# A change to a kernel

A Trainium2 kernel in Tile for eight cores. Each change is traced through the code before it is run; then its result is given, and at the end why.

## The inputs

From the reference program:

~~~python
D_MODEL = 1024
BATCH = 1
SEQ = 1024
DEPTH = 1
PLE_DIM = 256
ATTN_HEADS = 8
ATTN_KV_HEADS = 2
ATTN_HEAD_DIM = 64
ATTN_GROUPS = ATTN_HEADS // ATTN_KV_HEADS
WINDOW = 128
ATTN_BLOCK = 128
ROPE_THETA = 10000.0
DN_HEADS = 4
DN_HEAD_DIM = 128
DN_CONV = 4
DN_CHUNK = 64
D_FF = 4 * D_MODEL
EPS = 1e-6
ATTN_Q = ATTN_HEADS * ATTN_HEAD_DIM
ATTN_KV = ATTN_KV_HEADS * ATTN_HEAD_DIM
DN_W = DN_HEADS * DN_HEAD_DIM
MIX_WIDTH = ATTN_Q + DN_W
SPLIT_SIZES = (ATTN_Q, ATTN_KV, ATTN_KV, DN_W, DN_W, DN_W, DN_W, DN_HEADS, DN_HEADS)
D_IN = sum(SPLIT_SIZES)
CONV_CH = 3 * DN_W
kernel_name = "hybrid_swa_sink_gated_deltanet_block"
_drawn_inputs = setup_float32
def setup_float32(seed: int = 0) -> dict:
    key = jax.random.key(0)
    ks = jax.random.split(key, 20)
    f32 = jnp.float32
    nrm = lambda k, shape, s: jax.random.normal(k, shape, f32) * s
    gain = lambda k, shape: 1.0 + 0.02 * jax.random.normal(k, shape, f32)
    dt = jnp.exp(jax.random.uniform(ks[6], (DEPTH, DN_HEADS), f32, np.log(1e-3), np.log(1e-1)))
    return {
        "x": nrm(ks[0], (BATCH, SEQ, D_MODEL), 1.0),
        "p": nrm(ks[1], (DEPTH, BATCH, SEQ, PLE_DIM), 1.0),
        "norm_mix": gain(ks[2], (DEPTH, D_MODEL)),
        "w_in": nrm(ks[3], (DEPTH, D_MODEL, D_IN), D_MODEL ** -0.5),
        "conv_w": nrm(ks[4], (DEPTH, DN_CONV, CONV_CH), DN_CONV ** -0.5),
        "a_log": jnp.log(jax.random.uniform(ks[5], (DEPTH, DN_HEADS), f32, 1.0, 16.0)),
        "dt_bias": dt + jnp.log(-jnp.expm1(-dt)),
        "dn_norm": gain(ks[7], (DEPTH, DN_HEAD_DIM)),
        "sinks": nrm(ks[8], (DEPTH, ATTN_HEADS), 0.5),
        "w_o": nrm(ks[9], (DEPTH, MIX_WIDTH, D_MODEL), MIX_WIDTH ** -0.5),
        "norm_mlp": gain(ks[10], (DEPTH, D_MODEL)),
        "w_up": nrm(ks[11], (DEPTH, D_MODEL, D_FF), D_MODEL ** -0.5),
        "w_down": nrm(ks[12], (DEPTH, D_FF, D_MODEL), D_FF ** -0.5),
        "norm_ple": gain(ks[13], (DEPTH, D_MODEL)),
        "w_ple_gate": nrm(ks[14], (DEPTH, D_MODEL, D_MODEL), D_MODEL ** -0.5),
        "w_ple_proj": nrm(ks[15], (DEPTH, PLE_DIM, D_MODEL), PLE_DIM ** -0.5),
        "norm_final": gain(ks[16], (D_MODEL,)),
    }
def setup_float32(seed=0):
    import zlib
    import numpy as np
    out = dict(_drawn_inputs(seed))
    spreads = {}
    factors = {'norm_mix': 4.063,
     'dn_norm': 6.792,
     'sinks': 200.0,
     'norm_mlp': 11.824,
     'norm_ple': 200.0,
     'norm_final': 23.547,
     'p': 8.0,
     'w_ple_gate': 8.0,
     'w_ple_proj': 8.0}
    for name, (base, spread) in spreads.items():
        noise = np.random.default_rng([zlib.crc32(name.encode()), seed]).standard_normal(out[name].shape)
        drawn = base * np.exp(spread * noise) if base else spread * noise
        out[name] = __import__('jax').numpy.asarray(drawn.astype(out[name].dtype))
    for name, factor in factors.items():
        out[name] = (out[name] * factor).astype(out[name].dtype)
    return out
def setup_inputs():
    return {k: jnp.asarray(v).astype(jnp.bfloat16) for k, v in setup_float32(0).items()}
~~~

## The kernel

This version passes the check below. Parts that the changes do not touch are left out, as marked.

~~~python
import numpy as np
import ml_dtypes
from concourse import mybir, bass
from concourse.replica_groups import get_hbm_peer
BF = mybir.dt.bfloat16
F32 = mybir.dt.float32
ALU = mybir.AluOpType
ACTF = mybir.ActivationFunctionType
AX = mybir.AxisListType
EPS = 1e-6
def input_shard_spec():
    return {
        "p": (None, None, ("core_a", "core_b", "hbm"), None),
        "w_up": (None, None, "hbm"),
        "w_down": (None, "hbm", None),
    }
def _const_tables():
    r = np.arange(128)
    ident = np.eye(128)
    R = np.zeros((128, 128))
    for c in range(128):
        if c % 64 < 32:
# ... lines 23 to 27 left out
    for lev in range(7):
        n = 1 << lev
        M = ((r[:, None] // n) % 2 == 1) & (r[None, :] // n == r[:, None] // n - 1)
# ... lines 31 to 45 left out
def kernel(tc, ins, outs):
    nc = tc.nc
    out = outs[0]
    GROUPS = [list(range(8))]
# ... lines 50 to 54 left out
    with contextlib.ExitStack() as es:
        pool = es.enter_context(tc.sbuf_pool(name="main", bufs=1))
        wp = es.enter_context(tc.sbuf_pool(name="wstream", bufs=9))
        ps = es.enter_context(tc.psum_pool(name="ps", bufs=1))
        def sb(shape, dt, name, tag=None, bufs=None):
            if tag is None:
                return pool.tile(shape, dt, name=name)
            return pool.tile(shape, dt, name=name, tag=tag, bufs=bufs)
        def fA(name, n=512):
            return sb([128, n], F32, name, tag="fA", bufs=4)
        def fS(name, n=512):
            return sb([128, n], F32, name, tag="fS", bufs=3)
        def b1k(shape, name):
            return sb(shape, BF, name, tag="b1k", bufs=3)
        def bank(name, dt=F32, tag="A", bufs=None):
            bufs = {"A": 3, "B": 2, "S": 3}[tag]
            n = 512 if dt == F32 else 1024
            return ps.tile([128, n], dt, name=name, tag=tag, bufs=bufs)
        def flat(t):
            return t[:].rearrange("p h c -> p (h c)")
        x_d = ins["x"]
        w_in = ins["w_in"]
        V_, A_, P_, T_ = nc.vector, nc.scalar, nc.gpsimd, nc.tensor
        def wtile(name):
            return wp.tile([128, 8, 512], BF, name=name, tag="w")
# ... lines 80 to 87 left out
        for i in range(8):
            T_.matmul(pwarm[:], lhsT=Xl[0][:, 0, :], rhs=flat(Xl[0]), start=True, stop=True)
        com = sb([128, 11 * 128], BF, "com")
        A_.dma_start(out=com[:, 0:128], in_=common_d[:, 0:128])
        A_.dma_start(out=rows[0:8, :], in_=ins["norm_mix"][0, :].rearrange("(k p) -> k p", p=128))
        A_.dma_start(out=rows[8:56, :], in_=ins["conv_w"][0, :, :].rearrange("j (t p) -> (j t) p", p=128))
        dnb = sb([128, 1], BF, "dnb")
        P_.dma_start(out=dnb[:], in_=ins["dn_norm"][0, :].unsqueeze(1))
        sm = sb([128, 16], BF, "sm")
        A_.dma_start(out=com[:, 128:384], in_=common_d[:, 128:384])
        P_.dma_start(out=sm[:, 0:4], in_=ins["a_log"][0:1, :].broadcast_to([128, 4]))
        P_.dma_start(out=sm[:, 4:8], in_=ins["dt_bias"][0:1, :].broadcast_to([128, 4]))
        P_.dma_start(out=sm[:, 8:16], in_=ins["sinks"][0:1, :].broadcast_to([128, 8]))
        A_.preload_act_table_set("natural_log_exp_and_others")
        pid = nc.sync.partition_id()
        prev = (pid + 7) % 8
        x2 = sb([128, 2, 1024], BF, "x2")
        nc.sync.dma_start(out=x2[:, 1, :], in_=x_d[0, bass.ds(pid * 128, 128), :])
        nc.sync.dma_start(out=x2[:, 0, :], in_=x_d[0, bass.ds(prev * 128, 128), :])
        per = sb([128, 129], BF, "per")
        def wload(dst, lo, n, eng=nc.sync):
            eng.dma_start(out=dst, in_=w_in[0, :, lo : lo + n].rearrange("(k p) c -> p k c", p=128))
        wba = sb([128, 8, 8], BF, "wba")
        wk, wq, wv, wa, wkv, wz = [wtile(n) for n in ("wk", "wq", "wv", "wa", "wkv", "wz")]
        wload(wk[:, :, 0:256], 1280, 256)
        nc.sync.dma_start(out=per[:], in_=per_d[bass.ds(pid * 128, 128), :])
# ... lines 114 to 120 left out
        cs = sb([128, 2, 96], F32, "cs")
        nc.sync.dma_start(out=cs[:].rearrange("p b c -> p (b c)"), in_=cs_d[bass.ds(pid * 128, 128), :])
        wload(wz[:], 2304, 512)
        w_o = ins["w_o"]
        wo = []
        for i in range(2):
            t = wp.tile([128, 4, 1024], BF, name=f"wo{i}", tag="w")
            nc.sync.dma_start(out=t[:], in_=w_o[0, 512 * i : 512 * i + 512, :].rearrange("(t p) c -> p t c", p=128))
            wo.append(t)
        ident = com[:, 0:128]
        Rt = com[:, 128:256]
        triub = com[:, 256:384]
        ownm = com[:, 10 * 128 : 11 * 128]
        def lvl(l):
            return com[:, (3 + l) * 128 : (4 + l) * 128]
        ones = sb([128, 1], BF, "ones")
        V_.memset(ones[:], 1.0)
        onesf = sb([128, 128], F32, "onesf")
        V_.memset(onesf[:], 1.0)
        epst = sb([128, 1], F32, "epst")
        V_.memset(epst[:], EPS)
        nhalf = sb([128, 8], F32, "nhalf")
        V_.memset(nhalf[:], -0.5)
        LT = sb([128, 4, 128], BF, "LT", tag="tOn", bufs=8)
        On = [sb([128, 4, 128], BF, f"On{l}", tag="tOn", bufs=8) for l in range(7)]
        for l in range(2, 7):
            V_.memset(On[l][:], 0.0)
        pr = bank("rowsT", BF)
        T_.transpose(pr[:, 0:128], rows[:], ident)
        par = sb([128, 64], F32, "par")
        V_.tensor_copy(out=par[:], in_=pr[:, 0:64])
        gmix = par[:, 0:8]
        dnw = sb([128, 1], F32, "dnw")
        diag = sb([128, 48, 128], BF, "diag", tag="big12", bufs=1)
        def mkdiag(eng, base, tiles=range(4), after=None):
            for t in tiles:
                for j in range(4):
                  i = j * 12 + base + t
                  with tc.issue_after(after.ins) if after is not None else contextlib.nullcontext():
                    i_dg = eng.tensor_scalar(out=diag[:, i, :], in0=ident, scalar1=par[:, 8 + i : 9 + i], scalar2=0.5, op0=ALU.mult, op1=ALU.mult)
            return i_dg
        i_dgk = mkdiag(P_, 4)
        with tc.issue_after(i_dgk.ins):
            P_.tensor_copy(out=dnw[:], in_=dnb[:])
        uT = sb([128, 8, 256], BF, "uT", tag="u4", bufs=1)
        for i in range(2):
            xp = bank(f"xp1{i}", BF, tag="S")
            for k in range(4):
                T_.transpose(xp[:, k * 128 : (k + 1) * 128], x2[:, 1, (4 * i + k) * 128 : (4 * i + k + 1) * 128], ident)
            i_uto = V_.tensor_tensor(out=uT[:, 4 * i : 4 * i + 4, 128:256], in0=xp[:, 0:512].rearrange("p (k c) -> p k c", k=4),
                                     in1=gmix[:, 4 * i : 4 * i + 4].unsqueeze(2).broadcast_to([128, 4, 128]), op=ALU.mult)
        xp0 = bank("xp0", BF, tag="S")
        for k in range(8):
            T_.transpose(xp0[:, k * 128 : (k + 1) * 128], x2[:, 0, k * 128 : (k + 1) * 128], ident)
        with tc.issue_after(i_uto.ins):
            i_utp = V_.tensor_tensor(out=uT[:, :, 125:128], in0=xp0[:].rearrange("p (k c) -> p k c", k=8)[:, :, 125:128],
                                     in1=gmix.unsqueeze(2).broadcast_to([128, 8, 3]), op=ALU.mult)
        ssx = sb([128, 2], F32, "ssx")
        for blk in (1, 0):
            xsq = b1k([128, 1024], f"xsq{blk}")
            A_.activation(out=xsq[:], in_=x2[:, blk, :], func=ACTF.Square, scale=1.0 / 32, accum_out=ssx[:, blk : blk + 1])
        lnr = sb([128, 2], F32, "lnr")
        A_.activation(out=lnr[:], in_=ssx[:], func=ACTF.Ln, bias=epst[:])
        rs2 = sb([128, 2], F32, "rs2")
        i_rs2 = A_.activation(out=rs2[:], in_=lnr[:], func=ACTF.Exp, scale=-0.5)
        for k in range(6):
            with tc.issue_after(i_rs2.ins):
                i_u0c = A_.mul(out=uT[:, k, 0:125], in_=xp0[:, k * 128 : k * 128 + 125], mul=gmix[:, k : k + 1])
        flag = sb([128, 1], F32, "flag")
        with tc.issue_after(i_utp.ins):
            i_flag = V_.tensor_copy(out=flag[:], in_=per[:, 128:129])
        dgr = fA("dgr", 256)
        with tc.issue_after(i_flag.ins):
            V_.tensor_scalar(out=dgr[:, 0:128], in0=ident, scalar1=rs2[:, 0:1], scalar2=flag[:], op0=ALU.mult, op1=ALU.mult)
            i_dgr = V_.tensor_scalar(out=dgr[:, 128:256], in0=ident, scalar1=rs2[:, 1:2], scalar2=None, op0=ALU.mult)
        def dnproj_mm(nm, w, half, tag="B"):
            pp = bank(f"pp{nm}{half}", tag=tag)
            for tt in range(2):
                t = half * 2 + tt
                for k in range(8):
                    i_mm = T_.matmul(pp[:, tt * 131 : tt * 131 + 131], lhsT=w[:, k, t * 128 : (t + 1) * 128], rhs=uT[:, k, 125:256], start=k == 0, stop=k == 7)
            return pp, i_mm
        def dnproj_ev(xin, half, pp):
            return V_.tensor_tensor(out=xin[:, half * 2 : half * 2 + 2, 0:131], in0=pp[:, 0:262].rearrange("p (t c) -> p t c", t=2), in1=rb, op=ALU.mult)
        def dnproj(nm, w, after):
            xin = sb([128, 4, 132], BF, f"cin_{nm}")
            for half in range(2):
                with tc.issue_after(after.ins):
                    pp, i_mm = dnproj_mm(nm, w, half)
                dnproj_ev(xin, half, pp)
            return xin, i_mm
# ... lines 212 to 225 left out
        V_.tensor_copy(out=triuf[:], in_=triub)
# ... lines 227 to 234 left out
        A_.activation(out=ea[:], in_=sm[:, 0:4], func=ACTF.Exp)
        e1 = sb([128, 4], F32, "e1")
        A_.activation(out=e1[:], in_=ab[:], func=ACTF.Exp)
# ... lines 238 to 240 left out
        V_.scalar_tensor_tensor(out=spl[:], in0=ad[:], scalar=0.0, in1=l1[:], op0=ALU.max, op1=ALU.add)
        gt = sb([128, 4], F32, "gt")
        V_.scalar_tensor_tensor(out=gt[:], in0=spl[:], scalar=-1.0, in1=ea[:], op0=ALU.mult, op1=ALU.mult)
        rhalf = sb([128, 1], F32, "rhalf")
        V_.tensor_scalar(out=rhalf[:], in0=rown, scalar1=0.5, scalar2=None, op0=ALU.mult)
# ... lines 246 to 248 left out
        V_.tensor_scalar(out=beta[:], in0=beta[:], scalar1=0.5, scalar2=0.5, op0=ALU.mult, op1=ALU.add)
        gbx = sb([128, 4, 128], F32, "gbx", tag="fA", bufs=4)
        i_gbx = V_.tensor_copy(out=gbx[:], in_=gt[:].unsqueeze(2).broadcast_to([128, 4, 128]))
        def dnconv(nm, xin, base, tag="B"):
            a = sb([128, 4, 128], BF, f"act_{nm}")
            for half in range(2):
                pc = bank(f"pc{nm}{half}", tag=tag)
                for tt in range(2):
                    t = half * 2 + tt
                    for j in range(4):
                        i_pc = T_.matmul(pc[:, tt * 128 : (tt + 1) * 128], lhsT=diag[:, j * 12 + base + t, :], rhs=xin[:, t, j : j + 128], start=j == 0, stop=j == 3)
                th = fA(f"th_{nm}{half}", 256)
                with tc.issue_after(i_ln.ins):
                    A_.activation(out=th[:], in_=pc[:, 0:256], func=ACTF.Tanh)
                V_.scalar_tensor_tensor(out=flat(a)[:, half * 256 : half * 256 + 256], in0=th[:], scalar=1.0, in1=pc[:, 0:256], op0=ALU.add, op1=ALU.mult)
            return a, i_pc
# ... lines 265 to 272 left out
        V_.tensor_scalar(out=ngt[:], in0=pG[:, 0:4], scalar1=-1.0, scalar2=None, op0=ALU.mult)
        def sumsq(t, nm, after=None, after_a=None):
            p = bank(f"pss{nm}", tag="B")
            s2 = sb([128, 4, 128], BF, f"s2_{nm}", tag="s2", bufs=1)
            for half in range(2):
                sl = slice(half * 256, half * 256 + 256)
                with tc.issue_after(after_a.ins) if after_a is not None else contextlib.nullcontext():
                  i_s2 = A_.activation(out=flat(s2)[:, sl], in_=flat(t)[:, sl], func=ACTF.Square)
            for h in range(4):
              with tc.issue_after(after.ins) if after is not None else contextlib.nullcontext():
                T_.matmul(p[:, h : h + 1], lhsT=s2[:, h, :], rhs=ones[:], start=True, stop=True)
            se = sb([128, 4], F32, f"se_{nm}")
            V_.tensor_scalar(out=se[:], in0=p[:, 0:4], scalar1=EPS, scalar2=None, op0=ALU.add)
            return se, i_s2
# ... lines 287 to 291 left out
        D = sb([128, 4, 128], F32, "D", tag="f2", bufs=2)
# ... lines 293 to 300 left out
        V_.tensor_copy(out=glast[:], in_=pD[:].rearrange("p (h i) -> p h i", h=4)[:, :, 127])
        eG = sb([128, 4], F32, "eG")
        A_.activation(out=eG[:], in_=ngt[:], func=ACTF.Exp, scale=-1.0)
        dl = sb([128, 4], F32, "dl")
        A_.activation(out=dl[:], in_=glast[:], func=ACTF.Exp)
        kdl = sb([128, 4], F32, "kdl")
        V_.tensor_tensor(out=kdl[:], in0=glast[:], in1=ngt[:], op=ALU.add)
        A_.activation(out=kdl[:], in_=kdl[:], func=ACTF.Exp)
        r2 = sb([128, 4], F32, "r2")
        V_.reciprocal(out=r2[:], in_=se[:])
        rb2 = sb([128, 4], F32, "rb2")
        V_.tensor_tensor(out=rb2[:], in0=r2[:], in1=beta[:], op=ALU.mult)
        V = [sb([128, 2, 128], BF, f"V{c}") for c in range(2)]
        T = [sb([128, 2, 128], BF, f"T{c}") for c in range(2)]
# ... lines 315 to 344 left out
        for l in range(1, 7):
            n = 1 << l
            def blocks(ap, odd):
                return ap.rearrange("p (g two n) -> p g two n", two=2, n=n)[:, :, odd, :]
            for c in range(2):
                X = Xl[l - 1][:, 2 * c : 2 * c + 2, :]
# ... lines 351 to 373 left out
        mkdiag(V_, 8, after=i_gbx)
        mkdiag(V_, 0, after=i_gbx)
        rr = sb([128, 4], F32, "rr")
        P_.tensor_tensor(out=rr[:], in0=se[:], in1=nhalf[:, 0:4], op=ALU.pow)
# ... lines 378 to 383 left out
        def bc(t):
            return t[:, 0:4].unsqueeze(2).broadcast_to([128, 4, 128])
        def h4(p):
            return p[:, 0:512].rearrange("p (h c) -> p h c", h=4)
        pkt = bank("pkt", BF, tag="B")
        for h in range(4):
            T_.transpose(pkt[:, h * 128 : (h + 1) * 128], kT[:, h, :], ident)
        ktok = sb([128, 4, 128], BF, "ktok")
        A_.copy(out=flat(ktok), in_=pkt[:, 0:512])
        kg = sb([128, 4, 128], BF, "kg")
        for h in range(4):
            P_.tensor_scalar(out=kg[:, h, :], in0=ktok[:, h, :], scalar1=eG[:, h : h + 1], scalar2=-1.0, op0=ALU.mult, op1=ALU.mult)
        kd = sb([128, 4, 128], BF, "kd")
        for h in range(4):
            P_.tensor_scalar(out=kd[:, h, :], in0=ktok[:, h, :], scalar1=kds[:, h : h + 1], scalar2=1.0, op0=ALU.mult, op1=ALU.mult)
        vT, _ = dnconv("v", xin_v, 8)
        pvt = bank("pvt", BF, tag="B")
        for h in range(4):
            T_.transpose(pvt[:, h * 128 : (h + 1) * 128], vT[:, h, :], ident)
        vs = sb([128, 4, 128], BF, "vs")
        V_.tensor_tensor(out=vs[:], in0=pvt[:, 0:512].rearrange("p (h c) -> p h c", h=4), in1=bc(vsc), op=ALU.mult)
        dI = sb([128, 4, 128], BF, "dI")
        for h in range(4):
            P_.tensor_scalar(out=dI[:, h, :], in0=ident, scalar1=dl[:, h : h + 1], scalar2=1.0, op0=ALU.mult, op1=ALU.mult)
        wn = sb([128, 4, 128], BF, "wn")
        u = sb([128, 4, 128], BF, "u")
        ccin = sb([128, 4, 2, 192], BF, "ccin")
        for c in range(2):
            hs = slice(2 * c, 2 * c + 2)
            puw = bank(f"puw{c}")
            for i in range(2):
                T_.matmul(puw[:, i * 128 : (i + 1) * 128], lhsT=V[c][:, i, :], rhs=kg[:, 2 * c + i, :], start=True, stop=True)
            for i in range(2):
                T_.matmul(puw[:, 256 + i * 128 : 256 + (i + 1) * 128], lhsT=V[c][:, i, :], rhs=vs[:, 2 * c + i, :], start=True, stop=True)
            V_.tensor_copy(out=wn[:, hs, :], in_=puw[:, 0:256].rearrange("p (h c) -> p h c", h=2))
            A_.copy(out=u[:, hs, :], in_=puw[:, 256:512].rearrange("p (h c) -> p h c", h=2))
            pA = bank(f"pA{c}")
            T_.matmul(pA[:, 0:256], lhsT=ident, rhs=flat(dI)[:, 256 * c : 256 * c + 256], start=True, stop=False)
            for i in range(2):
                T_.matmul(pA[:, i * 128 : (i + 1) * 128], lhsT=wn[:, 2 * c + i, :], rhs=kd[:, 2 * c + i, :], start=False, stop=i == 1)
            for i in range(2):
                i_cc2 = T_.matmul(pA[:, 256 + i * 128 : 256 + (i + 1) * 128], lhsT=kd[:, 2 * c + i, :], rhs=u[:, 2 * c + i, :], start=True, stop=True)
            pA2 = pA[:, 0:256].rearrange("p (h c) -> p h c", h=2)
            V_.tensor_copy(out=ccin[:, hs, 0, 0:128], in_=pA2)
            A_.copy(out=ccin[:, hs, 1, 0:128], in_=pA2)
            i_cc = V_.tensor_copy(out=ccin[:, hs, :, 128:192], in_=pA[:, 256:512].rearrange("p (h two c) -> p h two c", h=2, two=2))
        def gate(dma, behind):
            tc.add_manual_dep(dma.ins, behind.ins.name, mybir.DependencyInfo(mybir.DependencyClass.Sync, mybir.DependencyReason.DATA), reason="keep the DMA queues free for the exchanges")
        wus = []
        def load_up(c, behind=None):
            wu = wp.tile([128, 8, 512], BF, name=f"wu{c}", tag="w")
            i_ld = nc.sync.dma_start(out=wu[:], in_=ins["w_up"][0, :, c * 512 : (c + 1) * 512].rearrange("(k p) c -> p k c", p=128))
            if behind is not None:
                gate(i_ld, behind)
            wus.append(wu)
        gbc = sb([128, 3, 1024], BF, "gbc")
        for i, nm in enumerate(["norm_mlp", "norm_ple"]):
            i_g = nc.sync.dma_start(out=gbc[:, i, :], in_=ins[nm][0:1, :].broadcast_to([128, 1024]))
            gate(i_g, i_cc)
        i_g = nc.sync.dma_start(out=gbc[:, 2, :], in_=ins["norm_final"][:].unsqueeze(0).broadcast_to([128, 1024]))
        pp_ = sb([128, 256], BF, "pple")
        i_pl = nc.sync.dma_start(out=pp_[:], in_=ins["p"][0, 0, :, :])
        gate(i_g, i_cc)
        gate(i_pl, i_cc)
        wpp = sb([128, 2, 1024], BF, "wpp")
        i_wp = nc.sync.dma_start(out=wpp[:], in_=ins["w_ple_proj"][0].rearrange("(k p) c -> p k c", p=128))
        gate(i_wp, i_cc)
        pz = bank("pz")
        def zproj(ks, after):
            for k in ks:
                with tc.issue_after(after.ins):
                    T_.matmul(pz[:], lhsT=uT[:, k, 128:256], rhs=wz[:, k, :], start=k == 0, stop=k == 7)
        zproj(range(3), i_cc2)
        rcv1 = sb([128, 8, 192], BF, "rcv1")
        with tc.collective(replica_groups=GROUPS, shared_outs=[rcv1[:]], sems=1) as cc:
            (rs,) = cc.sems
            inc = cc.remote_dma_broadcast_einops(rcv1[:], ccin[:].rearrange("p h two f -> p (h two) f"), remote_sem=rs, rearrange="R p S f -> S p R f")
            w_x1 = cc.wait_inc(rs, inc, acquire=[rcv1[:]])
        snd2 = sb([128, 8, 64], BF, "snd2")
        V_.memset(snd2[:, 0, :], 0.0)
        prb = sb([1, 2], BF, "prb")
        i_ps, i_cp = [None], [None]
        for r in range(1, 7):
            psn = bank(f"psn{r}")
            T_.matmul(psn[:, 0:64], lhsT=ident, rhs=rcv1[:, r, 128:192], start=True, stop=False)
            i_sc = T_.matmul(psn[:, 0:64], lhsT=rcv1[:, r, 0:128], rhs=rcv1[:, 0, 128:192] if r == 1 else snd2[:, r, :], start=False, stop=True)
            i_s7 = A_.copy(out=snd2[:, r + 1, :], in_=psn[:, 0:64])
            i_ps.append(i_sc)
            i_cp.append(i_s7)
        P_.tensor_copy(out=snd2[:, 1, :], in_=rcv1[:, 0, 128:192])
        rcv2 = sb([128, 8, 64], BF, "rcv2")
        with tc.collective(replica_groups=GROUPS, shared_outs=[rcv2[:]], sems=1) as cc:
            (rs,) = cc.sems
            inc = cc.remote_dma_broadcast_einops(rcv2[:], snd2[:], remote_sem=rs, rearrange="R p S f -> S p R f")
            cc.wait_inc(rs, inc, acquire=[rcv2[:]])
        load_up(0, i_s7)
        load_up(1)
# ... lines 481 to 483 left out
        for b in range(2):
            P_.tensor_scalar(out=csr[:, b, :], in0=cs[:, b, :], scalar1=rs2[:, b : b + 1], scalar2=1.0, op0=ALU.mult, op1=ALU.mult)
        qps = bank("qps", tag="S")
        for k in range(8):
          with tc.issue_after(i_lv[1].ins):
            T_.matmul(qps[:], lhsT=uT[:, k, 128:256], rhs=wa[:, k, :], start=k == 0, stop=k == 7)
        kvp = bank("kvp", tag="S")
        for b in (1, 0):
            for k in range(8):
              with tc.issue_after(i_lv[1].ins):
                T_.matmul(kvp[:, b * 256 : (b + 1) * 256], lhsT=uT[:, k, b * 128 : (b + 1) * 128], rhs=wkv[:, k, 0:256], start=k == 0, stop=k == 7)
        va = sb([128, 2, 128], BF, "va")
        for b in range(2):
            A_.mul(out=va[:, b, :], in_=kvp[:, b * 256 + 128 : (b + 1) * 256], mul=rs2[:, b : b + 1])
        t1 = fS("t1")
        t2 = fS("t2")
        qv = qps[:].rearrange("p (h two c) -> p h two c", two=2, c=32)
        t2v = t2[:].rearrange("p (h two c) -> p h two c", two=2, c=32)
        V_.tensor_tensor(out=t1[:].rearrange("p (h c) -> p h c", c=32), in0=qps[:].rearrange("p (h c) -> p h c", c=32),
                         in1=csr[:, 1, 0:32].unsqueeze(1).broadcast_to([128, 16, 32]), op=ALU.mult)
# ... lines 504 to 511 left out
        V_.tensor_tensor(out=t3[:, 0:256].rearrange("p (b h c) -> p b h c", b=2, c=32), in0=kv_.rearrange("p b (h c) -> p b h c", c=32),
                         in1=csr[:, :, 0:32].unsqueeze(2).broadcast_to([128, 2, 4, 32]), op=ALU.mult)
        kv5 = kv_.rearrange("p b (g two c) -> p b g two c", g=2, two=2)
        t35 = t3[:, 256:512].rearrange("p (b g two c) -> p b g two c", b=2, g=2, two=2)
        for i in range(2):
            V_.tensor_tensor(out=t35[:, :, :, i, :], in0=kv5[:, :, :, 1 - i, :], in1=csr[:, :, 32 + 32 * i : 64 + 32 * i].unsqueeze(2).broadcast_to([128, 2, 2, 32]), op=ALU.mult)
        ktk = sb([128, 256], BF, "ktk")
        V_.tensor_tensor(out=ktk[:], in0=t3[:, 0:256], in1=t3[:, 256:512], op=ALU.add)
        pqk = bank("pqk", BF, tag="S")
        for t in range(4):
            T_.transpose(pqk[:, t * 128 : (t + 1) * 128], qtk[:, t, :, :].rearrange("p g c -> p (g c)"), ident)
        for b in range(2):
            T_.transpose(pqk[:, 512 + b * 128 : 512 + (b + 1) * 128], ktk[:, b * 128 : (b + 1) * 128], ident)
        qr = sb([128, 4, 128], BF, "qr")
        kr = sb([128, 256], BF, "kr")
        if True:
            A_.copy(out=flat(qr), in_=pqk[:, 0:512])
            A_.copy(out=kr[:], in_=pqk[:, 512:768])
        xin_q, i_ppq = dnproj("q", wq, i_lv[2])
        qT, _ = dnconv("q", xin_q, 0)
        seq, _ = sumsq(qT, "q", i_ps[4], i_cp[2])
        oe0 = sb([128, 4], F32, "oe0")
        V_.tensor_scalar(out=oe0[:], in0=seq[:], scalar1=128.0 * EPS, scalar2=None, op0=ALU.mult)
        pkq = bank("pkq", tag="B")
        for h in range(4):
          with tc.issue_after(i_ps[1].ins):
            T_.matmul(pkq[:, h * 128 : (h + 1) * 128], lhsT=kT[:, h, :], rhs=qT[:, h, :], start=True, stop=True)
        aT = sb([128, 4, 128], BF, "aT")
        for h in range(4):
            V_.scalar_tensor_tensor(out=aT[:, h, :], in0=pkq[:, h * 128 : (h + 1) * 128], scalar=brr[:, h : h + 1], in1=D[:, h, :], op0=ALU.mult, op1=ALU.mult)
        qg = sb([128, 4, 128], BF, "qg")
        i_qg = V_.tensor_tensor(out=flat(qg), in0=flat(qT), in1=eGb[:], op=ALU.mult)
        with tc.issue_after(i_ps[5].ins):
            pQe = bank("pQe", tag="B")
            T_.matmul(pQe[:], lhsT=ident, rhs=flat(qg), start=True, stop=False)
            for h in range(4):
                i_qm = T_.matmul(pQe[:, h * 128 : (h + 1) * 128], lhsT=wn[:, h, :], rhs=aT[:, h, :], start=False, stop=h == 3)
        Qe = sb([128, 4, 128], BF, "Qe")
        i_qe = V_.tensor_copy(out=flat(Qe), in_=pQe[:])
        mixT = sb([128, 8, 128], BF, "mixT")
        mask = sb([128, 256], BF, "mask")
        with tc.issue_after(i_v.ins):
            V_.tensor_copy(out=mask[:, 0:128], in_=per[:, 0:128])
        with tc.issue_after(i_v.ins):
            V_.tensor_copy(out=mask[:, 128:256], in_=ownm)
        PT = sb([128, 4, 4, 128], BF, "PT")
        nsnk = sb([128, 4, 2], F32, "nsnk")
        with tc.issue_after(i_dgk.ins):
            P_.tensor_scalar(out=nsnk[:].rearrange("p a b -> p (a b)"), in0=sm[:, 8:16], scalar1=-1.0, scalar2=1.0, op0=ALU.mult, op1=ALU.mult)
        mx, nm, es_, rsum, den = [sb([128, 4, 2], F32, n) for n in ("mx", "nm", "es", "rsum", "den")]
        Ps = [sb([128, 2, 256], BF, f"P{h}") for h in range(4)]
        i_nm = None
        scs_all = []
        def exps(h0, after):
            for i in range(2):
                with tc.issue_after(after.ins):
                    i_ex = A_.activation(out=Ps[h0][:, i, :], in_=scs_all[h0 // 2][h0 % 2][:, i * 256 : (i + 1) * 256], func=ACTF.Exp, scale=0.125, bias=nm[:, h0, i : i + 1], accum_out=rsum[:, h0, i : i + 1])
            return i_ex
        for g in range(2):
            hs = slice(2 * g, 2 * g + 2)
            scs = []
            for par_ in range(2):
                h0 = g * 2 + par_
                sc = bank(f"sc{h0}", tag="A" if h0 == 3 else "S")
                scs.append(sc)
                for i in range(2):
                    t = 2 * par_ + i
                    with tc.issue_after((i_ps[2], i_ps[3], i_qm, i_qm)[h0].ins):
                        T_.matmul(sc[:, i * 256 : (i + 1) * 256], lhsT=ident, rhs=mask[:], start=True, stop=False)
                    T_.matmul(sc[:, i * 256 : (i + 1) * 256], lhsT=qr[64 * g : 64 * g + 64, t, :], rhs=kr[64 * g : 64 * g + 64, :], start=False, stop=True)
                with tc.issue_after((i_qg, i_qe, i_nm, i_nm)[h0].ins):
                    V_.tensor_reduce(out=mx[:, h0, :], in_=sc[:].rearrange("p (i c) -> p i c", i=2), axis=AX.X, op=ALU.max)
                i_nm = V_.scalar_tensor_tensor(out=nm[:, h0, :], in0=mx[:, h0, :], scalar=-0.125, in1=nsnk[:, h0, :], op0=ALU.mult, op1=ALU.min)
            scs_all.append(scs)
            V_.tensor_tensor(out=es_[:, hs, :], in0=nm[:, hs, :], in1=nsnk[:, hs, :], op=ALU.subtract)
            with tc.issue_after(i_s7.ins):
              i_es = A_.activation(out=es_[:, hs, :], in_=es_[:, hs, :], func=ACTF.Exp)
        exps(0, i_cp[4])
        exps(1, i_cp[6])
        i_ex = exps(2, i_cp[6])
        S = rcv2[:].rearrange("p (h two) c -> p h (two c)", h=4)
        po = bank("po")
        for h in range(4):
            sl = po[:, h * 128 : (h + 1) * 128]
            with tc.issue_after(i_sc.ins):
                T_.matmul(sl, lhsT=aT[:, h, :], rhs=u[:, h, :], start=True, stop=False)
            i_po = T_.matmul(sl, lhsT=Qe[:, h, :], rhs=S[:, h, :], start=False, stop=True)
        zproj(range(3, 8), i_po)
        osq = sb([128, 4], F32, "osq")
        junk = sb([128, 128], BF, "junk")
        for h in range(4):
            with tc.issue_after(i_ex.ins):
                i_sq = A_.activation(out=junk[:], in_=po[:, h * 128 : (h + 1) * 128], func=ACTF.Square, accum_out=osq[:, h : h + 1])
        zt = fS("zt")
        with tc.issue_after(i_sq.ins):
            i_zt = A_.activation(out=zt[:], in_=pz[:], func=ACTF.Tanh, scale=rhalf[:])
        exps(3, i_zt)
        oe = sb([128, 4], F32, "oe")
        orr = sb([128, 4], F32, "orr")
        on = sb([128, 4, 128], BF, "on")
        with tc.issue_after(i_nm.ins):
            V_.scalar_tensor_tensor(out=oe[:], in0=osq[:], scalar=1.0 / 128, in1=oe0[:], op0=ALU.mult, op1=ALU.add)
        P_.tensor_tensor(out=orr[:], in0=oe[:], in1=nhalf[:, 0:4], op=ALU.pow)
        V_.tensor_scalar(out=orr[:], in0=orr[:], scalar1=rhalf[:], scalar2=None, op0=ALU.mult)
        sz = sb([128, 4, 128], F32, "sz")
        V_.scalar_tensor_tensor(out=flat(sz), in0=zt[:], scalar=1.0, in1=pz[:], op0=ALU.add, op1=ALU.mult)
        for c in range(2):
            for h in (2 * c, 2 * c + 1):
                V_.scalar_tensor_tensor(out=on[:, h, :], in0=po[:, h * 128 : (h + 1) * 128], scalar=orr[:, h : h + 1], in1=sz[:, h, :], op0=ALU.mult, op1=ALU.mult)
            pOn = bank(f"pOn{c}", BF)
            for i in range(2):
                T_.transpose(pOn[:, i * 128 : (i + 1) * 128], on[:, 2 * c + i, :], ident)
            A_.mul(out=mixT[:, 4 + 2 * c : 6 + 2 * c, :].rearrange("p t q -> p (t q)"), in_=pOn[:, 0:256], mul=dnw[:])
        for g in range(2):
            hs = slice(2 * g, 2 * g + 2)
            with tc.issue_after(i_qe.ins):
                V_.tensor_tensor(out=den[:, hs, :], in0=rsum[:, hs, :], in1=es_[:, hs, :], op=ALU.add)
            V_.reciprocal(out=den[:, hs, :], in_=den[:, hs, :])
            for par_ in range(2):
                h0 = g * 2 + par_
                P = Ps[2 * g + par_]
                for i in range(2):
                    if g == 0:
                        P_.tensor_scalar(out=P[:, i, :], in0=P[:, i, :], scalar1=den[:, h0, i : i + 1], scalar2=1.0, op0=ALU.mult, op1=ALU.mult)
                    else:
                        V_.tensor_scalar(out=P[:, i, :], in0=P[:, i, :], scalar1=den[:, h0, i : i + 1], scalar2=None, op0=ALU.mult)
                pPT = bank(f"pPT{h0}", BF, tag="S")
                for i in range(2):
                    for b in range(2):
                      with tc.issue_after(i_po.ins):
                        T_.transpose(pPT[:, (i * 2 + b) * 128 : (i * 2 + b + 1) * 128], P[:, i, b * 128 : (b + 1) * 128], ident)
                if g == 0:
                    V_.tensor_copy(out=PT[:, h0, :, :].rearrange("p i q -> p (i q)"), in_=pPT[:, 0:512])
                else:
                    A_.copy(out=PT[:, h0, :, :].rearrange("p i q -> p (i q)"), in_=pPT[:, 0:512])
            pO = bank(f"pO{g}", tag="S")
            for hh in range(4):
                par_, i = hh // 2, hh % 2
                for b in range(2):
                    T_.matmul(pO[64 * i : 64 * i + 64, par_ * 128 : (par_ + 1) * 128], lhsT=va[:, b, 64 * g : 64 * g + 64], rhs=PT[:, g * 2 + par_, i * 2 + b, :], start=b == 0, stop=b == 1)
            A_.copy(out=mixT[:, 2 * g : 2 * g + 2, :].rearrange("p t q -> p (t q)"), in_=pO[:, 0:256])
        ph = [bank(f"ph{i}", tag="S") for i in range(2)]
        for i in range(2):
            T_.matmul(ph[i][:], lhsT=ident, rhs=x2[:, 1, i * 512 : (i + 1) * 512], start=True, stop=False)
        with tc.issue_after(i_po.ins):
            for i in range(2):
                for k in range(4):
                    T_.matmul(ph[i][:], lhsT=mixT[:, 4 + k, :], rhs=wo[1][:, k, i * 512 : (i + 1) * 512], start=False, stop=False)
        H = sb([128, 3, 1024], F32, "H", tag="big12", bufs=1)
        h1, h2, h3 = H[:, 0, :], H[:, 1, :], H[:, 2, :]
        def sumsq_half(src, i, st, name):
            jk = sb([128, 512], BF, f"jk_{name}{i}", tag="jk", bufs=2)
            A_.activation(out=jk[:], in_=src, func=ACTF.Square, scale=1.0 / 32, accum_out=st[:, i : i + 1])
        def rstd(st, name):
            s1 = sb([128, 1], F32, f"s1_{name}")
            P_.tensor_scalar(out=s1[:], in0=st[:, 0:1], scalar1=st[:, 1:2], scalar2=EPS, op0=ALU.add, op1=ALU.add)
            rv = sb([128, 1], F32, f"rv_{name}")
            P_.tensor_tensor(out=rv[:], in0=s1[:], in1=nhalf[:, 0:1], op=ALU.pow)
            return rv
        def gain_quarter(src, i, idx, g_, name, dst):
            sl = slice(i * 256, (i + 1) * 256)
            V_.tensor_tensor(out=g_[:, sl], in0=src, in1=gbc[:, idx, sl], op=ALU.mult)
            pt = bank(f"pt_{name}{i}", BF, tag="A")
            for k in range(2):
                T_.transpose(pt[:, k * 128 : (k + 1) * 128], g_[:, i * 256 + k * 128 : i * 256 + (k + 1) * 128], ident)
            i_gt = A_.copy(out=dst[:, 2 * i : 2 * i + 2, :].rearrange("p k c -> p (k c)"), in_=pt[:, 0:256])
            return i_gt
        hg = b1k([128, 1024], "hg")
        mT = b1k([128, 8, 128], "mT")
        st1 = sb([128, 2], F32, "st1")
        for i in range(2):
            for k in range(4):
                T_.matmul(ph[i][:], lhsT=mixT[:, k, :], rhs=wo[0][:, k, i * 512 : (i + 1) * 512], start=False, stop=k == 3)
            for q in range(2):
                sl = slice(i * 512 + q * 256, i * 512 + q * 256 + 256)
                i_mt = gain_quarter(ph[i][:, q * 256 : q * 256 + 256], 2 * i + q, 0, hg, "m", mT)
        with tc.issue_after(i_mt.ins):
          for i in range(2):
            sumsq_half(ph[i][:], i, st1, "m")
          for i in range(2):
            A_.copy(out=h1[:, i * 512 : (i + 1) * 512], in_=ph[i][:])
        rm = rstd(st1, "m")
        rm2 = sb([128, 1], F32, "rm2")
        V_.tensor_tensor(out=rm2[:], in0=rm[:], in1=rm[:], op=ALU.mult)
        def to_peer(cc, dst, src, sem):
            for arm in tc.SwitchCoreId([mybir.EngineType.Pool], n=128):
                peer = get_hbm_peer(arm.pa)
                cc.remote_dma(dst, src, remote_sem=sem, pid=peer.peer_pid, routing_id=peer.peer_routing_id, dma_engine_mask=peer.peer_dma_mask)
        pT_ = b1k([128, 8, 128], "pTr")
        with tc.collective(replica_groups=GROUPS, shared_outs=[pT_[:]], sems=1, alternate_barrier_sems=True) as cc:
            to_peer(cc, pT_[:], mT[:], cc.sems[0])
            cc.wait_inc(cc.sems[0], 16, acquire=[pT_[:]], expected_ns=2500)
        i_pt = P_.tensor_copy(out=prb[:, 0:1], in_=pT_[0:1, 0, 0:1])
        w_dn = ins["w_down"]
        wds = []
        for i in range(2):
            for c in range(2):
                wd = wp.tile([128, 8, 512], BF, name=f"wd{i}{c}", tag="w")
# ... lines 710 to 718 left out
        def up(src, nm):
            ats = []
            for c in range(4):
# ... lines 722 to 729 left out
                ats.append(at)
            return ats, i_up
        def down(ats, i, nm):
            pd = bank(f"pd{nm}{i}", tag="S")
            for ff in range(16):
                T_.matmul(pd[:], lhsT=ats[ff // 4][:, (ff % 4) * 128 : (ff % 4 + 1) * 128], rhs=wds[2 * i + ff // 8][:, ff % 8, :], start=ff == 0, stop=ff == 15)
            return pd
        at_o, i_up = up(mT, "o")
        at_p, _ = up(pT_, "p")
        sndp = sb([128, 1024], F32, "sndp", tag="u4", bufs=1)
        rcvp = sb([128, 1024], F32, "rcvp")
        with tc.collective(replica_groups=GROUPS, shared_outs=[rcvp[:]], sems=2, alternate_barrier_sems=True) as cc:
            for i in range(2):
                sl = slice(i * 512, (i + 1) * 512)
                pd = down(at_p, i, "p")
                A_.copy(out=sndp[:, sl], in_=pd[:])
                to_peer(cc, rcvp[:, sl], sndp[:, sl], cc.sems[i])
            for i in range(2):
                cc.wait_inc(cc.sems[i], 16, acquire=[rcvp[:, i * 512 : (i + 1) * 512]], expected_ns=2500)
        ppt = bank("ppt", BF, tag="S")
        for k in range(2):
          with tc.issue_after(i_up.ins):
            T_.transpose(ppt[:, k * 128 : (k + 1) * 128], pp_[:, k * 128 : (k + 1) * 128], ident)
        pTt = sb([128, 256], BF, "pTt")
        A_.copy(out=pTt[:], in_=ppt[:, 0:256])
# ... lines 755 to 775 left out
        V_.tensor_scalar(out=rnh[:], in0=rn[:], scalar1=0.5, scalar2=None, op0=ALU.mult)
# ... lines 777 to 787 left out
        of = b1k([128, 1024], "of")
# ... lines 789 to 792 left out
        ev = [wp.tile([128, 8, 512], BF, name=f"every{i}", tag="w") for i in range(2)]
# ... lines 794 to 800 left out
~~~

## The check

Each version is built for the chip and then run in the instruction-level simulator with its race detector on. The run must end, and the outputs must be finite and agree with the reference within bounds. A version can fail by a data race, a semaphore race, a deadlock, NaN or inf, wrong values, a read of memory that it has not written, or a refusal by the build. The simulator fills memory that was never written with NaN and refuses most reads of bytes that still belong to an earlier tile. Tile gives a tile its slot at its first write; tiles of one tag take their slots in the order in which the code first writes them, while other ready work may be reordered; a deadlock over slots is found when the kernel is built.

## Change 1, to the kernel above

~~~diff
--- before.py
+++ after.py
@@ -133,6 +133,8 @@
         ownm = com[:, 10 * 128 : 11 * 128]
         def lvl(l):
             return com[:, (3 + l) * 128 : (4 + l) * 128]
+        zero = sb([128, 128], BF, "zero")
+        P_.memset(zero[:], 0.0)
         ones = sb([128, 1], BF, "ones")
         V_.memset(ones[:], 1.0)
         onesf = sb([128, 128], F32, "onesf")
@@ -452,7 +454,8 @@
         def zproj(ks, after):
             for k in ks:
                 with tc.issue_after(after.ins):
-                    T_.matmul(pz[:], lhsT=uT[:, k, 128:256], rhs=wz[:, k, :], start=k == 0, stop=k == 7)
+                    i_z = T_.matmul(pz[:], lhsT=uT[:, k, 128:256], rhs=wz[:, k, :], start=k == 0, stop=k == 7)
+            return i_z
         zproj(range(3), i_cc2)
         rcv1 = sb([128, 8, 192], BF, "rcv1")
         with tc.collective(replica_groups=GROUPS, shared_outs=[rcv1[:]], sems=1) as cc:
@@ -529,9 +532,6 @@
             A_.copy(out=kr[:], in_=pqk[:, 512:768])
         xin_q, i_ppq = dnproj("q", wq, i_lv[2])
         qT, _ = dnconv("q", xin_q, 0)
-        seq, _ = sumsq(qT, "q", i_ps[4], i_cp[2])
-        oe0 = sb([128, 4], F32, "oe0")
-        V_.tensor_scalar(out=oe0[:], in0=seq[:], scalar1=128.0 * EPS, scalar2=None, op0=ALU.mult)
         pkq = bank("pkq", tag="B")
         for h in range(4):
           with tc.issue_after(i_ps[1].ins):
@@ -541,6 +541,9 @@
             V_.scalar_tensor_tensor(out=aT[:, h, :], in0=pkq[:, h * 128 : (h + 1) * 128], scalar=brr[:, h : h + 1], in1=D[:, h, :], op0=ALU.mult, op1=ALU.mult)
         qg = sb([128, 4, 128], BF, "qg")
         i_qg = V_.tensor_tensor(out=flat(qg), in0=flat(qT), in1=eGb[:], op=ALU.mult)
+        zproj([3], i_ps[1])
+        zproj([4], i_ps[4])
+        zproj([5], i_ps[6])
         with tc.issue_after(i_ps[5].ins):
             pQe = bank("pQe", tag="B")
             T_.matmul(pQe[:], lhsT=ident, rhs=flat(qg), start=True, stop=False)
@@ -548,6 +551,13 @@
                 i_qm = T_.matmul(pQe[:, h * 128 : (h + 1) * 128], lhsT=wn[:, h, :], rhs=aT[:, h, :], start=False, stop=h == 3)
         Qe = sb([128, 4, 128], BF, "Qe")
         i_qe = V_.tensor_copy(out=flat(Qe), in_=pQe[:])
+        S = rcv2[:].rearrange("p (h two) c -> p h (two c)", h=4)
+        po = bank("po")
+        for h in range(4):
+            sl = po[:, h * 128 : (h + 1) * 128]
+            with tc.issue_after(i_sc.ins):
+                T_.matmul(sl, lhsT=aT[:, h, :], rhs=u[:, h, :], start=True, stop=False)
+            i_po = T_.matmul(sl, lhsT=Qe[:, h, :], rhs=S[:, h, :], start=False, stop=True)
         mixT = sb([128, 8, 128], BF, "mixT")
         mask = sb([128, 256], BF, "mask")
         with tc.issue_after(i_v.ins):
@@ -576,9 +586,9 @@
                 scs.append(sc)
                 for i in range(2):
                     t = 2 * par_ + i
-                    with tc.issue_after((i_ps[2], i_ps[3], i_qm, i_qm)[h0].ins):
+                    with tc.issue_after((i_ps[2], i_ps[3], i_ps[6], i_po)[h0].ins):
                         T_.matmul(sc[:, i * 256 : (i + 1) * 256], lhsT=ident, rhs=mask[:], start=True, stop=False)
-                    T_.matmul(sc[:, i * 256 : (i + 1) * 256], lhsT=qr[64 * g : 64 * g + 64, t, :], rhs=kr[64 * g : 64 * g + 64, :], start=False, stop=True)
+                    i_s3 = T_.matmul(sc[:, i * 256 : (i + 1) * 256], lhsT=qr[64 * g : 64 * g + 64, t, :], rhs=kr[64 * g : 64 * g + 64, :], start=False, stop=True)
                 with tc.issue_after((i_qg, i_qe, i_nm, i_nm)[h0].ins):
                     V_.tensor_reduce(out=mx[:, h0, :], in_=sc[:].rearrange("p (i c) -> p i c", i=2), axis=AX.X, op=ALU.max)
                 i_nm = V_.scalar_tensor_tensor(out=nm[:, h0, :], in0=mx[:, h0, :], scalar=-0.125, in1=nsnk[:, h0, :], op0=ALU.mult, op1=ALU.min)
@@ -586,26 +596,31 @@
             V_.tensor_tensor(out=es_[:, hs, :], in0=nm[:, hs, :], in1=nsnk[:, hs, :], op=ALU.subtract)
             with tc.issue_after(i_s7.ins):
               i_es = A_.activation(out=es_[:, hs, :], in_=es_[:, hs, :], func=ACTF.Exp)
-        exps(0, i_cp[4])
-        exps(1, i_cp[6])
-        i_ex = exps(2, i_cp[6])
-        S = rcv2[:].rearrange("p (h two) c -> p h (two c)", h=4)
-        po = bank("po")
-        for h in range(4):
-            sl = po[:, h * 128 : (h + 1) * 128]
-            with tc.issue_after(i_sc.ins):
-                T_.matmul(sl, lhsT=aT[:, h, :], rhs=u[:, h, :], start=True, stop=False)
-            i_po = T_.matmul(sl, lhsT=Qe[:, h, :], rhs=S[:, h, :], start=False, stop=True)
-        zproj(range(3, 8), i_po)
+        i_e0 = exps(0, i_cp[4])
+        seq, _ = sumsq(qT, "q", i_ps[6], i_e0)
+        oe0 = sb([128, 4], F32, "oe0")
+        V_.tensor_scalar(out=oe0[:], in0=seq[:], scalar1=128.0 * EPS, scalar2=None, op0=ALU.mult)
+        i_ex = exps(1, i_cp[6])
+        i_zl = zproj(range(6, 8), i_s3)
+        ph = [bank(f"ph{i}", tag="B") for i in range(2)]
+        for i in range(2):
+          with tc.issue_after(i_zl.ins):
+            T_.matmul(ph[i][:], lhsT=ident, rhs=x2[:, 1, i * 512 : (i + 1) * 512], start=True, stop=False)
+        def keep(n, after):
+            for i in range(n):
+                with tc.issue_after(after.ins):
+                    T_.matmul(ph[i % 2][:], lhsT=zero[:], rhs=x2[:, 1, 0:512], start=False, stop=False)
+        keep(2, i_zl)
         osq = sb([128, 4], F32, "osq")
         junk = sb([128, 128], BF, "junk")
         for h in range(4):
             with tc.issue_after(i_ex.ins):
                 i_sq = A_.activation(out=junk[:], in_=po[:, h * 128 : (h + 1) * 128], func=ACTF.Square, accum_out=osq[:, h : h + 1])
+        i_ex = exps(2, i_sq)
+        i_ex = exps(3, i_ex)
         zt = fS("zt")
-        with tc.issue_after(i_sq.ins):
+        with tc.issue_after(i_ex.ins):
             i_zt = A_.activation(out=zt[:], in_=pz[:], func=ACTF.Tanh, scale=rhalf[:])
-        exps(3, i_zt)
         oe = sb([128, 4], F32, "oe")
         orr = sb([128, 4], F32, "orr")
         on = sb([128, 4, 128], BF, "on")
@@ -620,7 +635,8 @@
                 V_.scalar_tensor_tensor(out=on[:, h, :], in0=po[:, h * 128 : (h + 1) * 128], scalar=orr[:, h : h + 1], in1=sz[:, h, :], op0=ALU.mult, op1=ALU.mult)
             pOn = bank(f"pOn{c}", BF)
             for i in range(2):
-                T_.transpose(pOn[:, i * 128 : (i + 1) * 128], on[:, 2 * c + i, :], ident)
+                i_tp = T_.transpose(pOn[:, i * 128 : (i + 1) * 128], on[:, 2 * c + i, :], ident)
+            keep(1, i_tp)
             A_.mul(out=mixT[:, 4 + 2 * c : 6 + 2 * c, :].rearrange("p t q -> p (t q)"), in_=pOn[:, 0:256], mul=dnw[:])
         for g in range(2):
             hs = slice(2 * g, 2 * g + 2)
@@ -631,7 +647,7 @@
                 h0 = g * 2 + par_
                 P = Ps[2 * g + par_]
                 for i in range(2):
-                    if g == 0:
+                    if h0 == 2:
                         P_.tensor_scalar(out=P[:, i, :], in0=P[:, i, :], scalar1=den[:, h0, i : i + 1], scalar2=1.0, op0=ALU.mult, op1=ALU.mult)
                     else:
                         V_.tensor_scalar(out=P[:, i, :], in0=P[:, i, :], scalar1=den[:, h0, i : i + 1], scalar2=None, op0=ALU.mult)
@@ -639,24 +655,19 @@
                 for i in range(2):
                     for b in range(2):
                       with tc.issue_after(i_po.ins):
-                        T_.transpose(pPT[:, (i * 2 + b) * 128 : (i * 2 + b + 1) * 128], P[:, i, b * 128 : (b + 1) * 128], ident)
-                if g == 0:
-                    V_.tensor_copy(out=PT[:, h0, :, :].rearrange("p i q -> p (i q)"), in_=pPT[:, 0:512])
-                else:
-                    A_.copy(out=PT[:, h0, :, :].rearrange("p i q -> p (i q)"), in_=pPT[:, 0:512])
+                        i_tp = T_.transpose(pPT[:, (i * 2 + b) * 128 : (i * 2 + b + 1) * 128], P[:, i, b * 128 : (b + 1) * 128], ident)
+                keep(2, i_tp)
+                V_.tensor_copy(out=PT[:, h0, :, :].rearrange("p i q -> p (i q)"), in_=pPT[:, 0:512])
             pO = bank(f"pO{g}", tag="S")
             for hh in range(4):
                 par_, i = hh // 2, hh % 2
                 for b in range(2):
-                    T_.matmul(pO[64 * i : 64 * i + 64, par_ * 128 : (par_ + 1) * 128], lhsT=va[:, b, 64 * g : 64 * g + 64], rhs=PT[:, g * 2 + par_, i * 2 + b, :], start=b == 0, stop=b == 1)
+                    i_tp = T_.matmul(pO[64 * i : 64 * i + 64, par_ * 128 : (par_ + 1) * 128], lhsT=va[:, b, 64 * g : 64 * g + 64], rhs=PT[:, g * 2 + par_, i * 2 + b, :], start=b == 0, stop=b == 1)
+            keep(2, i_tp)
             A_.copy(out=mixT[:, 2 * g : 2 * g + 2, :].rearrange("p t q -> p (t q)"), in_=pO[:, 0:256])
-        ph = [bank(f"ph{i}", tag="S") for i in range(2)]
-        for i in range(2):
-            T_.matmul(ph[i][:], lhsT=ident, rhs=x2[:, 1, i * 512 : (i + 1) * 512], start=True, stop=False)
-        with tc.issue_after(i_po.ins):
-            for i in range(2):
-                for k in range(4):
-                    T_.matmul(ph[i][:], lhsT=mixT[:, 4 + k, :], rhs=wo[1][:, k, i * 512 : (i + 1) * 512], start=False, stop=False)
+        for k in (0, 1, 4, 5, 6, 7):
+            for i in range(2):
+                T_.matmul(ph[i][:], lhsT=mixT[:, k, :], rhs=wo[k // 4][:, k % 4, i * 512 : (i + 1) * 512], start=False, stop=False)
         H = sb([128, 3, 1024], F32, "H", tag="big12", bufs=1)
         h1, h2, h3 = H[:, 0, :], H[:, 1, :], H[:, 2, :]
         def sumsq_half(src, i, st, name):
@@ -680,7 +691,7 @@
         mT = b1k([128, 8, 128], "mT")
         st1 = sb([128, 2], F32, "st1")
         for i in range(2):
-            for k in range(4):
+            for k in range(2, 4):
                 T_.matmul(ph[i][:], lhsT=mixT[:, k, :], rhs=wo[0][:, k, i * 512 : (i + 1) * 512], start=False, stop=k == 3)
             for q in range(2):
                 sl = slice(i * 512 + q * 256, i * 512 + q * 256 + 256)
~~~

### Trace

1. Hunks in diff order.
 - New SBUF tile `zero`, [128,128] BF, 256 B per partition, set by `P_.memset`.
 - `zproj` now returns its last matmul (`pz`, tag A).
 - The `sumsq(qT, "q", ...)` block is removed here and moved later (`pssq`, tag B).
 - `zproj([3])`, `([4])`, `([5])` are spread behind `i_ps[1]`, `i_ps[4]`, `i_ps[6]`.
 - `S` and `po` (tag A) move above the score loop.
 - Scores sc2 and sc3 go behind `i_ps[6]` and `i_po`; `i_s3` is named.
 - The exps are re-ordered, and `zproj(range(6, 8), i_s3)` follows them. `ph` moves from tag S to tag B and `keep` is added.
 - `keep` calls follow `pOn`, `pPT` and `pO`. The P scaling stays on `P_` only for h0 == 2, and all `PT` copies go to `V_`.
 - The output projection runs k in (0,1,4,5,6,7), then k in 2..3.

2. Names first. Is each handle defined before use? `i_ps` is `[None]` plus six entries, so indices 1, 2, 3, 4, 5, 6 exist. `i_po` is set in the moved block, before the tuple `(i_ps[2], i_ps[3], i_ps[6], i_po)[h0]`. `i_s3` after the loops is the last matmul of sc3. `i_e0` comes from `exps(0, i_cp[4])`, which returns `i_ex`. `i_zl` is the k=7 matmul and `i_tp` is set before each `keep` that takes it. `exps` reads `scs_all`, filled for both g by then. Each `issue_after` edge links instructions of the same engine: PE to PE for `keep`, ACT to ACT for `exps` and the Square in `sumsq`. Every name is bound in time.

3. Does `zero` hold zeros when read? `P_.memset(zero[:], 0.0)` writes all 128 columns, and GpSimd may write SBUF. Its reader, `lhsT=zero[:]`, is a tracked access, so a semaphore orders it. The tile has its own name and no shared tag. The growth is 256 B per partition; the total cannot be formed with lines left out.

4. Does `keep` alter the sum? It computes `zero.T @ x2[:, 1, 0:512]`, a [128,512] fp32 result filling one bank exactly. x2 is finite bf16 data, so every product is 0 and nothing becomes NaN. `start=False` adds where the written bit is set. The bit is set by `T_.matmul(ph[i][:], lhsT=ident, ..., start=True, stop=False)`, which covers the whole bank on all partitions. Could a `keep` run before that? Both write the same PSUM tile on TensorE and keep queue order, and the Trainium skill (PSUM page) states that matmuls start and complete in program order. All `keep` calls are coded before the `stop=k == 3` matmul and before any reader of `ph`. The sum is unchanged.

5. Tag A, three banks. Code order of first writes is pz, psn1..psn6, po, sc3, pOn0, pOn1. pz holds one bank while the psn tiles rotate over two. po takes psn5's bank after `i_cp[5]`; sc3 takes psn6's after `i_s7`. Does po wait on anything behind it? Its first matmul needs aT and u; the second needs Qe and rcv2. rcv2 needs snd2, finished by `i_s7` and the Pool copy, neither of which needs po or a later score. pOn0 needs a third bank: `exps(3, i_ex)` frees sc3, and the `sz` operation together with `zt` frees pz. `on` needs sz, so at least those banks are free when pOn0 is written. pOn1 takes the next. No circular wait on A.

6. Tag B, two banks. Code order is ppq0, ppq1, pcq0, pcq1, pkq, pQe, pssq, ph0, ph1. pssq needs the bank of pkq, released by the four aT operations, which wait on no later B tile. Its matmuls need s2, from Square behind `i_e0`; `i_e0` needs sc0 and nm[:, 0], and sc0 is only behind `i_ps[2]`. ph0 takes pQe's bank after the Qe copy, and ph1 takes pssq's bank after `se`. Could the wait for ph1 hold up pssq on PE? The pssq matmuls precede ph1 in first-write order and are needed by neither `i_zl` nor sc3, so the slot comes free. ph0 and ph1 then hold both B banks until the h1 copies. Does anything before those copies need B? The printed tail uses A for `pt_` and S for `pPT`, `pO`, pd and ppt. Any tag in the left-out `up` body follows the h1 copies in code order, and those need only `i_mt`. B drains.

7. Tag S, three banks. sc0, sc1 and sc2 replace qps, kvp and pqk. pPT0 follows exps(0), pPT1 follows exps(1), and pO0 follows exps(2). exps(2) sits behind `i_sq`, hence behind po and rcv2, none of which needs an S tile later than sc2. pPT2, pPT3 and pO1 follow the PT and mixT copies. Removing ph from S only loosens it.

8. The ACT chain: exps(0), sumsq Squares, exps(1), four osq Squares, exps(2), exps(3), zt. osq needs i_po. exps(3) needs nm3, from sc3 behind `i_po`. zt needs pz complete: k=6,7 behind `i_s3`. PE reaches `i_s3` without exps(1..3), because sc3 takes an A bank. Does a PE item before `i_s3` wait on ACT work after it? The po matmuls wait on collective 2, fed by `i_s7`, which is earlier. The chain closes forwards.

9. Written bits in po: for h=1, `start=True` clears the whole bank's bits, as the skill's zero-region rule says. If all four first matmuls ran ahead of the Qe matmuls, h=0's partial would be overwritten. That reordering would need same-tile TensorE writes to leave queue order; Tile keeps two TensorE accesses to one bank in queue order, so each pair finishes before the next start. pz: k=0 starts, then 3, 4, 5, 6, 7 in code order, `stop` at 7; each k appears once.

10. Projection indices: `wo[k // 4][:, k % 4]` for k=0 gives wo[0] row block 0, for k=5 wo[1] block 1, for k=7 wo[1] block 3. With k=2,3 later on wo[0], the set 0..7 is complete once for each i. mixT columns 0,1 come from pO0, 2,3 from pO1 and 4..7 from pOn0 and pOn1, all written before these reads. `gain_quarter` on ph[0] reads after its k=3 while PE writes ph[1], a different bank.

11. Operands: the PT copies read PSUM bf16 on VectorE into SBUF, a legal read. Pool scaling for h0=2 touches only SBUF P and den. pO keeps its groups. The moved oe0 precedes its reader `oe`, and s2 with bufs=1 has its former user released by earlier matmuls.

12. No fault was found. The riskiest new access is the accumulation by `keep` into an open ph group; it closes on the `start=True` identity matmul written earlier into the same bank and on zero operands. The remaining uncertainty is bank B use in unprinted lines and the SBUF total. The forecast is a pass.

Verdict before the run: it passes the check (chance of passing: 85 in 100).

### Result

The version passed the check.

## Why change 1 passed

A near version deadlocked:

~~~text
concourse.bass_interp.DeadlockException: Deadlock detected!
Tile pssq_1018 (needed by I-1022, InstMatmult from kernel.py::285) is waiting for a slot of tag 'B' of pool 'ps' (bufs=2); all of that tag's slots are held by ph0_1000, ph1_1001.
If the tiles on a line above must be live at the same time, raise bufs= for their tag or give some of them another tag.
Core 0, ins I-1023, InstMatmult from kernel.py::285 deadlocked waiting for instruction I-1022, InstMatmult from kernel.py::285 to start in instruction I-1023
Core 0, ins I-1024, InstMatmult from kernel.py::285 deadlocked waiting for instruction I-1023, InstMatmult from kernel.py::285 to start in instruction I-1024
[cut]
~~~

From that version to this one:

~~~diff
--- before.py
+++ after.py
@@ -597,5 +597,8 @@
             with tc.issue_after(i_s7.ins):
               i_es = A_.activation(out=es_[:, hs, :], in_=es_[:, hs, :], func=ACTF.Exp)
-        exps(0, i_cp[4])
+        i_e0 = exps(0, i_cp[4])
+        seq, _ = sumsq(qT, "q", i_ps[6], i_e0)
+        oe0 = sb([128, 4], F32, "oe0")
+        V_.tensor_scalar(out=oe0[:], in0=seq[:], scalar1=128.0 * EPS, scalar2=None, op0=ALU.mult)
         i_ex = exps(1, i_cp[6])
         i_zl = zproj(range(6, 8), i_s3)
@@ -619,7 +622,4 @@
         with tc.issue_after(i_ex.ins):
             i_zt = A_.activation(out=zt[:], in_=pz[:], func=ACTF.Tanh, scale=rhalf[:])
-        seq, _ = sumsq(qT, "q", i_po, i_sq)
-        oe0 = sb([128, 4], F32, "oe0")
-        V_.tensor_scalar(out=oe0[:], in0=seq[:], scalar1=128.0 * EPS, scalar2=None, op0=ALU.mult)
         oe = sb([128, 4], F32, "oe")
         orr = sb([128, 4], F32, "orr")
~~~

The fragile place is tag B, with two banks. Up to `ph1`, its last first writes in the printed code are pkq, pQe, pssq, ph0 and ph1. `seq, _ = sumsq(qT, "q", i_ps[6], i_e0)` stands before the `ph` tiles. So pssq takes pkq's bank after the four aT operations, ph0 takes pQe's after the Qe copy, and ph1 takes pssq's once `se` is computed.

The near version called `sumsq(qT, "q", i_po, i_sq)` after `zt`, behind `ph`. Its message says pssq waits for a slot of tag 'B' (bufs=2) whose slots are held by ph0 and ph1. By the code, those are freed only after `gain_quarter`, `sumsq_half` and the h1 copies. These need the closing `stop=k == 3` matmul, which follows the k=4..7 matmuls on mixT 4..7. Those columns need pOn, `on`, `orr`, `oe` and `oe0`, and `oe0` reads `seq` from pssq. That is a cycle.

The deciding rule, from the checker's text and the message: tiles of one tag take slots in code order of first write, and a tile whose tag is full waits for a release. The new position puts pssq's release before ph1. `keep` adds zeros to the open groups.

On a chip. No chip run of this version is shown, and a pass in the simulator leaves that open.

The trace in hindsight. The forecast was right. Step 6 decided it: its order pssq, ph0, ph1 and its claim that ph1 takes pssq's bank after `se` match the code, and the near version's message shows the reverse order failing. Step 9 is false in "k=0 starts, then 3, 4, 5, 6, 7": `zproj(range(3), i_cc2)` issues k=0, 1 and 2 first, so 1 and 2 come between; each k still appears once, eight in all. Step 1 is false in "The P scaling stays on `P_` only for h0 == 2": before the change `P_` scaled h0 0 and 1, so those two move to `V_` and h0 == 2 moves from `V_` to `P_`. Step 1 is also false in saying that `zproj(range(6, 8), i_s3)` follows the exps: it follows `exps(0, ...)` and `exps(1, ...)`, while exps 2 and 3 come after it. Step 5 is false in "pOn0 needs a third bank": pz, po and sc3 already hold all three A banks, so pOn0 is a fourth tile that needs one of them released, as the rest of the step shows happening. Step 12 calls `keep` "The riskiest new access", which is a judgment and not a claim that the run refutes, but the tag B order is the place that broke in the near version. The pass settles the two doubts step 12 left open, bank B use in the left-out lines and the SBUF total. Both rested on left-out lines.

To carry over. When accumulators that stay open for a long time move into a PSUM tag with few banks and hold all of them, list that tag's first writes in code order, and check that every tile whose result the accumulators' closing depends on is first written before them.
